# A change to a kernel

A Trainium2 kernel in raw Bass. Each change is traced through the code before it is run; then its result is given, and at the end why.

## The inputs

From the reference program:

~~~python
D_MODEL = 1024
BATCH = 1
SEQ = 512
DEPTH = 1
ATT_HEADS = 8
ATT_KV_HEADS = 2
ATT_HEAD_DIM = 64
ROT_DIM = ATT_HEAD_DIM // 4
ROPE_THETA = 500000.0
WINDOW = 128
ATT_BLOCK = 128
HG_HEADS = 4
HG_DIM = 128
HG_CHUNK = 64
ATT_WIDTH = ATT_HEADS * ATT_HEAD_DIM
KV_WIDTH = ATT_KV_HEADS * ATT_HEAD_DIM
HG_WIDTH = HG_HEADS * HG_DIM
MIX_WIDTH = ATT_WIDTH + HG_WIDTH
IN_SIZES = (ATT_WIDTH, KV_WIDTH, KV_WIDTH, HG_WIDTH, HG_WIDTH, HG_WIDTH, HG_WIDTH, HG_WIDTH)
IN_WIDTH = ATT_WIDTH + 2 * KV_WIDTH + 5 * HG_WIDTH
D_FF = 2816
FFN_RES_WEIGHT = 0.5
EPS = 1e-6
NEG_INF = -1e30
kernel_name = "hymba_swa_hgrn2_macaron_encoder"
_drawn_inputs = setup_inputs
def setup_inputs(seed: int = 0) -> dict:
    key = jax.random.key(seed)
    ks = jax.random.split(key, 24)
    f32 = jnp.float32
    def w(k, shape, fan_in):
        return jax.random.normal(k, shape, f32) * (fan_in ** -0.5)
    def gain(k, shape):
        return 1.0 + 0.02 * jax.random.normal(k, shape, f32)
    return {
        "x": jax.random.normal(ks[0], (BATCH, SEQ, D_MODEL), f32),
        "ffn1_pre_norm": gain(ks[1], (DEPTH, D_MODEL)),
        "ffn1_post_norm": gain(ks[2], (DEPTH, D_MODEL)),
        "ffn1_w_gate": w(ks[3], (DEPTH, D_MODEL, D_FF), D_MODEL),
        "ffn1_w_up": w(ks[4], (DEPTH, D_MODEL, D_FF), D_MODEL),
        "ffn1_w_down": w(ks[5], (DEPTH, D_FF, D_MODEL), D_FF),
        "mix_pre_norm": gain(ks[6], (DEPTH, D_MODEL)),
        "mix_post_norm": gain(ks[7], (DEPTH, D_MODEL)),
        "w_in": w(ks[8], (DEPTH, D_MODEL, IN_WIDTH), D_MODEL),
        "attn_sink": 0.5 * jax.random.normal(ks[9], (DEPTH, ATT_HEADS), f32),
        "attn_out_norm": gain(ks[10], (DEPTH, ATT_WIDTH)),
        "hgrn_lb_fwd": 0.1 * jax.random.normal(ks[11], (DEPTH + 1, HG_WIDTH), f32),
        "hgrn_lb_bwd": 0.1 * jax.random.normal(ks[12], (DEPTH + 1, HG_WIDTH), f32),
        "hgrn_out_norm": gain(ks[13], (DEPTH, HG_DIM)),
        "w_out": w(ks[14], (DEPTH, MIX_WIDTH, D_MODEL), MIX_WIDTH),
        "ffn2_pre_norm": gain(ks[15], (DEPTH, D_MODEL)),
        "ffn2_post_norm": gain(ks[16], (DEPTH, D_MODEL)),
        "ffn2_w_gate": w(ks[17], (DEPTH, D_MODEL, D_FF), D_MODEL),
        "ffn2_w_up": w(ks[18], (DEPTH, D_MODEL, D_FF), D_MODEL),
        "ffn2_w_down": w(ks[19], (DEPTH, D_FF, D_MODEL), D_FF),
    }
def setup_inputs(seed=0):
    import zlib
    import numpy as np
    out = dict(_drawn_inputs(seed))
    spreads = {}
    factors = {'ffn1_pre_norm': 3.014,
     'ffn1_post_norm': 4.543,
     'mix_post_norm': 11.357,
     'attn_sink': 8.0,
     'attn_out_norm': 55.595,
     'hgrn_lb_fwd': 153.344,
     'hgrn_lb_bwd': 32.487,
     'hgrn_out_norm': 95.633,
     'ffn2_pre_norm': 19.771,
     'ffn2_post_norm': 121.066}
    for name, (base, spread) in spreads.items():
        noise = np.random.default_rng([zlib.crc32(name.encode()), seed]).standard_normal(out[name].shape)
        drawn = base * np.exp(spread * noise) if base else spread * noise
        out[name] = __import__('jax').numpy.asarray(drawn.astype(out[name].dtype))
    for name, factor in factors.items():
        out[name] = (out[name] * factor).astype(out[name].dtype)
    return out
~~~

## The kernel

This version passes the check below. Parts that the changes do not touch are left out, as marked.

~~~python
import numpy as np
import concourse.bass as bass
from concourse import mybir
from contextlib import ExitStack
P = 128
TOK = 512
D = 1024
F = 2816
KD = D // P
KF = F // P
KP = KF // 2
TT = TOK // P
HQ, HKV, DH = 8, 2, 64
G = HQ // HKV
NH = 4
ROT = 16
THETA = 500000.0
WINDOW = 128
EPS = 1e-6
SCALE = DH ** -0.5
NSLOT = 4
TAIL = 4
BIG = 8e30
SLOT = KD * P
C_Q, C_K, C_V = 0, 512, 640
# ... lines 26 to 32 stand in the diff
N_DOWN = 2 * KP
FFN1 = 0
MIX = N_UP + N_DOWN
MIX_UNITS = 26
OUT = MIX + MIX_UNITS
# ... lines 38 to 45 stand in the diff
    counts = (3,) * 10 + (2,) + (1, 1, 1, 1, 1, 2, 1, 1, 1, 1, 1) + (0, 2, 1, 2, 1, 1, 1, 1, 1, 1, 1) + (1, 2, 1, 2, 1, 2, 1, 2, 0, 0, 0)
    parts = [(n, p) for n in range(4 + 3, MIX_UNITS) for p in range(4)]
    return parts[:8], [[parts.pop(8) for _ in range(c)] for c in counts]
def squares():
    out = [("x", 0, c) for c in range(TT)]
    out += [("y", 1, 0, c) for c in range(TT)]
    for c in range(TT):
        out += [("y", 1, 1, c), ("x", 1, c)]
    out += [("a", c) for c in range(TT)]
    for c in range(TT):
        out += [("y", 2, 0, c), ("y", 2, 1, c), ("x", 2, c)]
    out += [("y", 3, h, c) for h in range(2) for c in range(TT)]
    return out
def host_tables():
    pos = np.arange(TOK, dtype=np.float32)
    half = ROT // 2
    inv = np.exp(np.float32(-np.log(THETA)) * np.arange(half, dtype=np.float32) * np.float32(2.0 / ROT)).astype(np.float32)
    ang = (pos[:, None] * inv[None, :]).astype(np.float32).astype(np.float64)
    cos = np.ones((P, TOK), np.float32)
    sin = np.zeros((P, TOK), np.float32)
    for s in range(2):
        for d in range(half):
            a, b = s * DH + d, s * DH + half + d
            cos[a] = cos[b] = np.cos(ang[:, d])
            sin[a], sin[b] = -np.sin(ang[:, d]), np.sin(ang[:, d])
    ident = np.eye(P, dtype=np.float32)
    q = np.arange(P)[:, None]
    k = np.arange(3 * P)[None, :] - P
    band = np.where(np.abs(k - q) <= WINDOW, 0.0, -BIG).astype(np.float32)
    levels = []
    s = np.arange(P)
    for lv in range(7):
# ... lines 78 to 89 left out
def encoder_layer(nc, io, out):
# ... lines 91 to 93 left out
    with ctx:
        def sb(name, shape, dt=fp32, to=ctx):
            return to.enter_context(nc.sbuf_tensor(name, shape, dt))
        def sem(name):
            return ctx.enter_context(nc.semaphore(name))
        NV = 4 * NH + 1
        vec_rows = sb("vec_rows", [NV, P])
        vecs = sb("vecs", [P, NV])
        lbr = vecs[:, 0:4 * NH].rearrange("p (d r h) -> p d r h", d=2, r=2)
# ... lines 103 to 121 left out
        ps = [ctx.enter_context(nc.psum_tensor(f"ps{b}", [P, 512], fp32)) for b in range(8)]
        BC = ps[7]
        def place(*wanted):
            with ExitStack() as region:
                return [region.enter_context(nc.sbuf_tensor(n, s, d)) for n, s, d in wanted]
# ... lines 127 to 139 left out
        _, S = place(("to_S", [P, 85 * K + K // 2], fp32), ("S", [P, SRING, 3 * P], fp32))
# ... lines 141 to 144 left out
        HG = [Qh[:, 0, :]] + [W[:, 0, h, :] for h in range(1, NH)]
# ... lines 146 to 148 left out
        hgn = vecs[:, 4 * NH:NV]
# ... lines 150 to 155 left out
        second_full = [sem(f"second_full{j}") for j in range(G)]
# ... lines 157 to 159 left out
        weights_in, att_norm_in = sem("weights_in"), sem("att_norm_in")
        vecs_turned, lb_max, lb_exp = (sem(n) for n in ("vecs_turned", "lb_max", "lb_exp"))
        y_ready, squared, z_done, y_summed, root_y = (sem(n) for n in ("y_ready", "squared", "z_done", "y_summed", "root_y"))
        x_ready, root_x, xhat_ready, x_turned, xh_ready, xl_ready = (
            sem(n) for n in ("x_ready", "root_x", "xhat_ready", "x_turned", "xh_ready", "xl_ready"))
        gate_sig, gate_taken, up_scaled, h_ready = (sem(n) for n in ("gate_sig", "gate_taken", "up_scaled", "h_ready"))
        vchain, pchain = sem("vchain"), sem("pchain")
        wide_ready, wide_sig, wide_taken = (sem(n) for n in ("wide_ready", "wide_sig", "wide_taken"))
        proj_taken, proj_sig, decay_done = sem("proj_taken"), sem("proj_sig"), sem("decay_done")
        query_tanh = sem("query_tanh")
        keys_grown, keys_mixed = sem("keys_grown"), sem("keys_mixed")
        base_ready, gated, tree_ready = sem("base_ready"), sem("gated"), sem("tree_ready")
        scores_ready, scores_masked, scores_copied = sem("scores_ready"), sem("scores_masked"), sem("scores_copied")
        pv_done, o_copied = sem("pv_done"), sem("o_copied")
        rope_clear, rope_summed, rope_high, rope_done, va_turned, va_ready = (
            sem(n) for n in ("rope_clear", "rope_summed", "rope_high", "rope_done", "va_turned", "va_ready"))
        rot_in = [sem(f"rot_in{b}") for b in range(4)]
        o_squared, osq, oroot_ready, o_scaled, tree_grown = (
            sem(n) for n in ("o_squared", "osq", "oroot_ready", "o_scaled", "tree_grown"))
        out_gate_sig, out_gate_ready = sem("out_gate_sig"), sem("out_gate_ready")
        s_ready, s_max, s_exp, s_soft, e_ready = (
            sem(n) for n in ("s_ready", "s_max", "s_exp", "s_soft", "e_ready"))
        pt_ready, pt_even, pt_odd, att_pv_done, att_copied = (
            sem(n) for n in ("pt_ready", "pt_even", "pt_odd", "att_pv_done", "att_copied"))
        aroot_ready, att_mixed = sem("aroot_ready"), sem("att_mixed")
        turned_a, turned_o, o_gated, mixh_a, mixh_o, mixl_a, mixl_o = (
            sem(n) for n in ("turned_a", "turned_o", "o_gated", "mixh_a", "mixh_o", "mixl_a", "mixl_o"))
        stored = sem("stored")
        w_of = {s: (io[f"ffn{s}_w_gate"][0].rearrange("(k p) f -> p k f", p=P),
                    io[f"ffn{s}_w_up"][0].rearrange("(k p) f -> p k f", p=P),
                    io[f"ffn{s}_w_down"][0].rearrange("(k p) f -> p k f", p=P)) for s in (1, 2)}
        w_in = io["w_in"][0].rearrange("(k p) f -> p k f", p=P)
# ... lines 192 to 198 stand in the diff
        GATES = [n for n, u in enumerate(MIXU) if u[0] == "gate"]
        COPIED = [n for n, u in enumerate(MIXU) if u[0] in ("k", "v", "q")]
# ... lines 201 to 207 stand in the diff
            return beat - ATT_BEAT
        def att_item(i):
            return 0 <= i < ITEMS
        def keys_at(b):
            return max(b - 1, 0), 3 if 0 < b < TT - 1 else 2
        def copied(n):
            j = COPIED.index(n)
            return (TMP if j % 4 < 2 else AT01)[:, j % 2, :]
        def rot_home(n):
            return (KK[:, 0, 0, :] if MIXU[n][0] == "k" else QS[:, HKV * MIXU[n][1], :]).bitcast(fp32)
        def rot_count(n):
# ... lines 219 to 225 stand in the diff
        def chunk(c):
            return slice(c * P, (c + 1) * P)
        def half_k(h):
            return slice(4 * h, 4 * h + 4)
        def y_bank(s, c, h):
            return ps[(4, 2, 6, 4)[c] + h] if s == 2 else ps[(0 if h else 4) + c]
        def z_count(s, c, h):
            return 8 * (s - 1) + (2 * c + h if s == 2 else 4 * h + c) + 1
        def square_count(*what):
            return SQUARES.index(what) + 1
        def half_count(s, c, h):
            return 8 * s + 2 * c + h + 1
        def turn_bank(s, c, h):
            return y_bank(s, c, h) if s else ps[(2 if c == 1 else 4) + h]
        def wait_y(e, s, c, h):
            first = (None, FFN1, None, FFN2)[s]
            if s == 2:
                if c < TT - 1:
                    e.wait_ge(y_ready, 3 * (s - 1) + c + 1)
                else:
                    e.wait_ge(unit_used, OUT + KD)
            elif h == 0:
                e.wait_ge(unit_used, first + N_UP + KP)
            elif c < TT - 1:
                e.wait_ge(y_ready, 3 * (s - 1) + c + 1)
            else:
                e.wait_ge(unit_used, first + N_UP + N_DOWN)
        GOFF = [0, 0, 256, 384, 448, 480, 496, 504, 508]
        def whole_decay(h, lv):
            if lv == 0:
                return Fg[:, h % 2, :, :]
# ... lines 257 to 261 left out
        def _(sp):
# ... lines 263 to 268 left out
            def load_pair(n, j):
                sp.wait_ge(lo_done, n - NSLOT + 1)
                dst = raw[:, n % NSLOT, :].rearrange("p (k s d) -> p s k d", k=KD, s=HKV)
                for s, full in enumerate((raw_full[n % NSLOT], second_full[j])):
                    c = C_Q + (s * G + j) * DH
                    sp.dma_start(dst[:, s], w_in[:, :, c:c + DH]).then_inc(full, 16)
            def swap_rows(n):
                j = COPIED.index(n)
# ... lines 277 to 308 left out
            for u, unit in enumerate(MIXU):
# ... lines 310 to 316 left out
                elif unit[0] == "hi":
                    load(MIX + u, 0, w_in[:, unit[1]:unit[1] + 2, C_HI:C_HI + 4 * P])
                elif unit[0] == "gate":
                    load(MIX + u, 0, w_in[:, :, C_HG + unit[1] * P:C_HG + (unit[1] + 1) * P])
                else:
                    c = (C_HQ, C_HFF, C_HFB)[unit[2]] + unit[1] * P if unit[0] == "head" else {"k": C_K, "v": C_V}[unit[0]]
                    load(MIX + u, 0, w_in[:, :, c:c + P])
                if u - 6 in TURNED:
# ... lines 325 to 330 left out
            sp.wait_ge(pv_done, NH)
            sp.wait_ge(s_ready, ITEMS)
# ... lines 333 to 342 left out
        def _(pool):
# ... lines 344 to 363 left out
            def query_gate(h, d):
                b = h % 2
                pool.wait_ge(proj_sig, 3 * h + 2 + d)
# ... lines 367 to 385 left out
            for u in range(MIX_UNITS + 4):
                lo_by_parts(MIX + u)
                made = MIXU[u - 3] if 3 <= u < MIX_UNITS + 3 else ("none",)
                if made[0] == "head" and made[2]:
# ... lines 390 to 398 left out
        def _(act):
            def hi(n, quarter=0):
# ... lines 401 to 404 left out
                if OUT + 4 <= n < FFN2:
                    act.wait_ge(pv_done, NH)
                    act.wait_ge(s_ready, ITEMS)
                    to = EH[n - OUT - 4]
                elif FFN2 <= n < FFN2 + NSLOT:
                    act.wait_ge(unit_used, n - 2 * NSLOT + 1)
                elif n >= NSLOT:
# ... lines 412 to 419 left out
            def preload(func):
                nc.scalar.activation(small[:, 33 + loaded[0]:34 + loaded[0]], eps[:, :], func)
                loaded[0] += 1
# ... lines 423 to 450 left out
            def ffn(f, first):
                preload(ACT.Sigmoid)
                def sig(used, a):
                    act.wait_ge(unit_used, used)
                    nc.scalar.activation(SQX[:, a, :], ps[2 * a][:, :], ACT.Sigmoid).then_inc(gate_sig, 1)
# ... lines 456 to 465 left out
                preload(ACT.Sqrt)
# ... lines 467 to 472 left out
            for name in ("hgrn_lb_fwd", "hgrn_lb_bwd"):
                act.dma_start(vec_rows[row:row + 2 * NH, :], io[name].rearrange("r (h p) -> (r h) p", p=P)).then_inc(const_in, 16)
                row += 2 * NH
            act.dma_start(sink[:, :], io["attn_sink"][0].partition_broadcast(P)).then_inc(const_in, 16)
            act.dma_start(vec_rows[4 * NH:NV, :], io["hgrn_out_norm"]).then_inc(const_in, 16)
            act.wait_ge(set_up, 1)
            preload(ACT.Sqrt)
# ... lines 480 to 495 left out
            nc.scalar.activation(lbr, lbr, ACT.Exp).then_inc(lb_exp, 1)
# ... lines 497 to 519 left out
            preload(ACT.Sigmoid)
            def wide_sigmoid(c):
# ... lines 522 to 529 left out
                nc.scalar.activation(SQX[:, c % 2, :], ps[c][:, :], ACT.Sigmoid).then_inc(wide_sig, 1)
            def mix_keys(h, lv):
# ... lines 532 to 537 left out
                elif h:
# ... lines 539 to 545 left out
            def head_sigmoid(n):
                h, t = MIXU[n][1:]
                act.wait_ge(unit_used, MIX + n + 1)
                if t == 0:
                    q = Qh[:, h % 2, :]
                    nc.scalar.activation(q, ps[bank_of(n)][:, :], ACT.Tanh, scale=0.5).then_inc(query_tanh, 1)
                    act.wait_ge(query_tanh, h + 1)
                    nc.scalar.activation(q, q, ACT.Identity, bias=half_one[:, :], scale=0.5).then_inc(proj_sig, 1)
                else:
                    f, at = Fg[:, h % 2, t - 1, :], 4 * (t - 1) + h
                    nc.scalar.activation(f, ps[bank_of(n)][:, :], ACT.Tanh, scale=0.5).then_inc(proj_sig, 1)
                    act.wait_ge(proj_sig, 3 * h + t + 1)
                    nc.scalar.activation(f, f, ACT.Identity, bias=middle[:, at:at + 1], scale=reach[:, at:at + 1]).then_inc(decay_done, 1)
                    act.wait_ge(decay_done, 4 * h + 2 * t - 1)
                    if h >= 2:
                        act.wait_ge(pv_done, h - 1)
                    nc.scalar.activation(W[:, h % 2, (K_F, K_B)[t - 1], :], f, ACT.Identity, bias=ones[:, :], scale=-1.0)\
                        .then_inc(decay_done, 1)
# ... lines 564 to 567 left out
            for n in range(4, 7):
                ahead(MIX + n + 3)
                head_sigmoid(n)
            def copy_unit(n):
                j = COPIED.index(n)
                act.wait_ge(unit_used, MIX + n + 1)
                if j >= 4:
                    last = COPIED[j - 4]
                    if MIXU[last][0] == "v":
                        act.wait_ge(va_turned, 1)
                    else:
                        act.wait_ge(rope_summed, TURNED.index(last) + 1)
                nc.scalar.activation(copied(n), ps[bank_of(n)][:, :], ACT.Copy).then_inc(proj_taken, 1)
            def high_turned(n):
                r = TURNED.index(n)
                act.wait_ge(rope_summed, r + 1)
                bank = ps[bank_of(n)]
# ... lines 585 to 593 left out
            def out_gate_sigmoid(n):
# ... lines 595 to 600 left out
                nc.scalar.activation(SQX[:, 0, :], ps[bank_of(n)][:, :], ACT.Tanh, scale=0.5).then_inc(out_gate_sig, 1)
            def copy_scores(h, g):
# ... lines 603 to 606 left out
                nc.scalar.activation(SX[:, g - 8, w], ps[4 + (11 * h + g) % 2][:, w], ACT.Copy).then_inc(scores_copied, 1)
            def take_values(h):
                act.wait_ge(pv_done, h + 1)
                if h < NH - 1:
# ... lines 611 to 620 left out
            def exp(i):
# ... lines 622 to 626 left out
                nc.scalar.activation(w, w, ACT.Exp, bias=nm8[b % 2][:, n:n + 1], scale=-1.0,
                                     accum_out=l8[b % 2][:, n:n + 1]).then_inc(s_exp, 1)
                if n == HQ - 1:
                    act.wait_ge(e_ready, b + 1)
                    nc.scalar.activation(e8[b % 2], e8[b % 2], ACT.Exp).then_inc(s_soft, 1)
            def copy_weights(i):
                act.wait_ge(pt_ready, i + 1)
                if i >= 2:
                    act.wait_ge(att_pv_done, i - 1)
                else:
                    act.wait_ge(rope_summed, len(TURNED))
                w = slice(0, keys_at(i // HQ)[1] * P)
                nc.scalar.activation(PT[:, i % 2, w], ps[3][:, w], ACT.Copy).then_inc((pt_even, pt_odd)[i % 2], 1)
            def square_att(c):
                act.wait_ge(att_copied, c + 1)
                if c == TT - 1:
                    act.wait_ge(out_gate_ready, NH)
                square(AT[3] if c == 2 else SQX[:, 0, :], AT[c], 1.0, ass[:, c:c + 1], "a", c)
            def root_att(c):
                act.wait_ge(squared, square_count("a", c))
                nc.scalar.activation(aroot[:, c:c + 1], ass[:, c:c + 1], ACT.Sqrt, bias=eps[:, :], scale=1.0 / (HQ * DH))\
                    .then_inc(aroot_ready, 1)
            def high_att(c):
                act.wait_ge(turned_a, c + 1)
                act.wait_ge(unit_used, OUT)
                nc.scalar.activation(XH[:, 0:4, chunk(c)], turned_bank("a", c)[:, :].rearrange("p (k t) -> p k t", k=4),
                                     ACT.Copy).then_inc(mixh_a, 1)
            def high_o(h):
                act.wait_ge(o_gated, h + 1)
                act.wait_ge(unit_used, OUT)
                nc.scalar.activation(XH[:, 4 + h, :], turned_bank("o", h)[:, :], ACT.Copy).then_inc(mixh_o, 1)
            at = 7
            for n, p in FIRST:
# ... lines 660 to 666 stand in the diff
                if att_item(i - 2):
                    copy_weights(i - 2)
                if g < 7:
                    mix_keys(h, g)
                elif g >= 8:
                    copy_scores(h, g)
                for n in MADE[k - 3]:
# ... lines 674 to 679 stand in the diff
                    root_o(0, 3)
                    root_att(0)
                    root_att(1)
                if k == HIGH_BEAT:
                    high_att(0)
                for n in MADE[k]:
                    at = n + 1
                    if MIXU[n][0] == "head":
                        head_sigmoid(n)
                    elif MIXU[n][0] == "gate":
                        out_gate_sigmoid(n)
                    else:
                        copy_unit(n)
                if h and not g:
# ... lines 694 to 704 stand in the diff
            root_att(2)
            ahead(OUT + 5)
# ... lines 707 to 713 stand in the diff
            high_att(2)
            high_att(3)
            square_y(2, 0, 0)
            first_y(2, 0)
            first_x(2, 0)
            square_y(2, 1, 0)
            first_y(2, 1)
            first_x(2, 1)
            split_high(2, 0)
            square_y(2, 2, 0)
            first_y(2, 2)
            ahead(FFN2)
            first_x(2, 2)
            ahead(FFN2 + 1)
            split_high(2, 1)
            ahead(FFN2 + 3)
            square_y(2, 3, 0)
            first_y(2, 3)
            split_high(2, 2)
            first_x(2, 3)
            split_high(2, 3)
            ffn(1, FFN2)
            for c in range(TT):
                first_y(3, c)
        @block.tensor
        def _(pe):
            def three(dst, s, k, xh, xl, first, last):
                w = slice(k * P, (k + 1) * P)
                nc.tensor.matmul(dst, WH[:, s, w], xh, start=first, stop=False)
                nc.tensor.matmul(dst, WH[:, s, w], xl, start=False, stop=False)
                return nc.tensor.matmul(dst, WL[:, s, w], xh, start=False, stop=last)
# ... lines 745 to 748 left out
            def turn(s, c):
                for h in range(2):
# ... lines 751 to 755 left out
                    elif s == 2:
                        pe.wait_ge(x_ready, half_count(1, c, 1))
                        pe.wait_ge(squared, square_count("y", 2, 1, c))
                    elif c >= 2:
# ... lines 760 to 763 left out
            def warm(n):
                for _ in range(n):
                    nc.tensor.matmul(ps[0][:, 0:P], ident[:, :], ident[:, :], start=True, stop=True)
# ... lines 767 to 778 left out
            def first_units(f, first):
# ... lines 780 to 782 left out
                for part in range(2):
                    t = slice(part * 2 * P, (part + 1) * 2 * P)
                    for u in range(NSLOT):
# ... lines 786 to 791 left out
                        for k in range(KD):
                            mm = three(ps[u][:, t], (first + u) % NSLOT, k, XH[:, k, t], XL[:, k, t], not k, k == KD - 1)
                        if part:
                            mm.then_inc(unit_used, 1)
                        elif f and u == 1:
                            turn(s, 3)
                        elif not f and u < 2:
                            turn(s, 2 + u)
                            if u:
                                pe.wait_ge(const_in, CONST_IN)
                                nc.tensor.transpose(ps[6][:, 0:NV], vec_rows[:, :], ident[0:NV, 0:NV]).then_inc(vecs_turned, 1)
            def ffn(f, first):
                first_units(f, first)
                with pe.Fori(0, KF // 2 - 1) as i:
                    for a in range(2):
                        pe.wait_ge(up_scaled, i * 2 + (KF * f + a + 1))
                        for b in range(2):
                            whole(first + NSLOT + 2 * a + b, i, ps[2 * a + b])
# ... lines 810 to 817 left out
                for h in range(2):
                    for u in range(KP - TAIL * h):
# ... lines 820 to 822 left out
                        elif not u:
# ... lines 824 to 827 left out
                for c in range(TT):
                    for u in range(KP - TAIL, KP):
# ... lines 830 to 834 left out
                        elif u == KP - 1:
# ... lines 836 to 843 left out
            for h in range(2):
                mm = nc.tensor.matmul(ps[6 + h][:, :], SQ[0:1, 0, 0:P], TMP[0:1, h, :], start=True, stop=True)
# ... lines 846 to 851 left out
            def wide(n, k0, cs, last):
                s = n % NSLOT
                for c in cs:
                    for kk in range(2):
                        k, w = k0 + kk, slice(kk * TOK, (kk + 1) * TOK)
                        mm = three_rows(ps[c][:, :], XH[:, k, chunk(c)], XL[:, k, chunk(c)], WH[:, s, w], WL[:, s, w], not k, k == KD - 1)
# ... lines 858 to 865 left out
            def scores(h, g):
# ... lines 867 to 873 left out
                to = ps[4 + n % 2]
                if not g:
                    pe.wait_ge(base_ready, h + 1)
                elif g == 1:
# ... lines 878 to 885 left out
                elif g < 8:
# ... lines 887 to 889 left out
                elif g == 8:
# ... lines 891 to 895 left out
                elif g == 9:
# ... lines 897 to 918 left out
            def turn_unit(n):
                j = COPIED.index(n)
# ... lines 921 to 924 left out
            def bank_free(n):
# ... lines 926 to 928 left out
                elif not earlier:
                    pe.wait_ge(wide_taken, NARROW.index(n) + 1)
                elif earlier[0] in HEADED:
                    pe.wait_ge(proj_sig, HEADED.index(earlier[0]) + 1)
                elif earlier[0] in GATES:
                    pe.wait_ge(out_gate_ready, GATES.index(earlier[0]) + 1)
                elif earlier[0] in TURNED:
                    pe.wait_ge(rope_done, TURNED.index(earlier[0]) + 1)
                else:
                    pe.wait_ge(proj_taken, COPIED.index(earlier[0]) + 1)
            for u in range(4):
                pe.wait_ge(lo_done, MIX + u + 1)
                for c in range(2):
                    if not u:
                        pe.wait_ge(xl_ready, half_count(1, c, 1))
                    wide(MIX + u, 2 * u, (c,), TT)
                if u == 1:
                    turn(1, 3)
            for c in range(2, TT):
                pe.wait_ge(xl_ready, half_count(1, c, 1))
                for u in range(4):
                    wide(MIX + u, 2 * u, (c,), TT - 1)
            for n in range(4, 7):
                bank_free(n)
                whole(MIX + n, 0, ps[bank_of(n)])
            def att_score(i):
                b, n = divmod(i, HQ)
                k0, nk = keys_at(b)
                j, kv = n // 2, n % 2
                if i:
                    pe.wait_ge(s_max, i)
                else:
                    pe.wait_ge(rope_done, len(TURNED) - 1)
                if i < HQ:
                    pe.wait_ge(rope_done, 2 + j)
                for a in range(2):
                    mm = nc.tensor.matmul(ps[2][:, 0:nk * P], QS[:, n, chunk(b)], KK[:, kv, a, k0 * P:(k0 + nk) * P],
                                          start=not a, stop=a == 1)
                mm.then_inc(s_ready, 1)
            def att_turn(i):
                nk = keys_at(i // HQ)[1]
                pe.wait_ge(s_exp, i + 1)
# ... lines 971 to 977 stand in the diff
            def att_values(i):
                b, n = divmod(i, HQ)
                k0, nk = keys_at(b)
                pe.wait_ge((pt_even, pt_odd)[i % 2], copied_count(i))
# ... lines 982 to 989 stand in the diff
                                          VA[:, k0 + c, kv * DH:(kv + 1) * DH], start=not c, stop=c == nk - 1)
                mm.then_inc(att_pv_done, 1)
            def turn_att(c):
                pe.wait_ge(att_mixed, c + 1)
                if c == 0:
                    pe.wait_ge(out_gate_ready, 3)
                elif c == 1:
                    pe.wait_ge(mixl_o, 2)
                elif c == 2:
                    pe.wait_ge(mixl_a, 2)
                else:
                    pe.wait_ge(mixl_o, 4)
                for t in range(4):
                    mm = nc.tensor.transpose(turned_bank("a", c)[:, chunk(t)], AT[c][:, chunk(t)], ident[:, :])
                mm.then_inc(turned_a, 1)
            def turn_o(h):
                pe.wait_ge(o_scaled, h + 1)
                if h == 0:
                    pe.wait_ge(out_gate_ready, 4)
                elif h == 1:
                    pe.wait_ge(mixl_a, 1)
                elif h == 2:
                    pe.wait_ge(mixl_o, 1)
                else:
                    pe.wait_ge(mixl_o, 3)
                for c in range(TT):
                    mm = nc.tensor.transpose(turned_bank("o", h)[:, chunk(c)], OS[:, c, chunk(h)], ident[:, :])
                mm.then_inc(turned_o, 1)
            def out_tile(c, n):
                if not n:
                    pe.wait_ge(mixl_a, c + 1)
                    if c == 0:
                        pe.wait_ge(scores_copied, 3 * NH)
                    elif c == 1:
                        pe.wait_ge(s_max, ITEMS)
                        pe.wait_ge(pt_odd, ITEMS // 2)
                    elif c == 2:
                        pe.wait_ge(att_copied, TT)
                        pe.wait_ge(o_scaled, NH)
                    else:
                        pe.wait_ge(xl_ready, half_count(2, 0, 1))
                elif n >= 4:
# ... lines 1032 to 1037 left out
                    mm = three_rows(y_bank(2, c, h)[:, :], XH[:, n, chunk(c)], XL[:, n, chunk(c)], wh[:, f], wl[:, f], not n, n == KD - 1)
                if c == TT - 1:
                    mm.then_inc(unit_used, 1)
                elif n == KD - 1:
                    mm.then_inc(y_ready, 1)
            def part(n, p):
                if not p:
                    bank_free(n)
                quarter_unit(MIX + n, ps[bank_of(n)], p)
            for n, p in FIRST:
                part(n, p)
            for k in range(BEATS):
                i = item_at(k)
                if k == 10:
                    pe.wait_ge(wide_taken, TT)
                scores(*divmod(k, 11))
                if att_item(i):
                    att_score(i)
                for n in MADE[k - 2]:
                    if MIXU[n][0] == "v":
                        turn_unit(n)
                for n, p in BEAT[k]:
                    part(n, p)
                if k and not k % 11:
                    values(k // 11 - 1)
                if att_item(i - 1):
                    att_turn(i - 1)
                if att_item(i - 2):
                    att_values(i - 2)
                if k == TURN_BEAT:
                    turn_att(0)
                elif k == TURN_BEAT + 1:
# ... lines 1070 to 1083 stand in the diff
            turn_o(3)
            for n in range(4):
                out_tile(1, n)
            turn_att(2)
            out_tile(0, 6)
            out_tile(0, 7)
            turn_att(3)
            for n in range(4, 8):
                out_tile(1, n)
            for n in range(8):
                if n == 4:
                    turn(2, 0)
                out_tile(2, n)
            for n in range(8):
                if n == 4:
                    turn(2, 1)
                out_tile(3, n)
            ffn(1, FFN2)
        @block.vector
        def _(dve):
            steps = [0]
            def step(ins):
                ins.then_inc(vchain, 1)
                steps[0] += 1
                dve.wait_ge(vchain, steps[0])
            def scale_y(s, c, h):
                wait_y(dve, s, c, h)
                dve.wait_ge(squared, square_count("y", s, h, c))
                if (c, h) == (0, 0):
                    dve.wait_ge(weights_in, (None, 2, 4, 5)[s] * 16)
                four = "p (k t) -> p k t"
                y = y_bank(s, c, h)[:, :].rearrange(four, k=4)
# ... lines 1116 to 1131 left out
            def normed(s, c):
                dve.wait_ge(root_x, 4 * s + c + 1)
                step(nc.vector.reciprocal(stats[:, s, R_X, c:c + 1], stats[:, s, ROOT_X, c:c + 1]))
                for h in range(2):
# ... lines 1136 to 1138 left out
                    by = GQ[s][:, h, :] if s else ps[6 + h][:, :]
# ... lines 1140 to 1148 left out
            def ffn(f, first):
                hh, hl = hid[f]
                base = steps[0]
                with dve.Fori(0, KF // 2) as i:
                    for a in range(2):
# ... lines 1154 to 1156 left out
                        nc.vector.tensor_tensor(TMP[:, a, :], ps[2 * a][:, :], SQX[:, a, :], ALU.mult).then_inc(gate_taken, 1)
                        dve.wait_ge(gate_taken, n)
                        dve.wait_ge(unit_used, i * NSLOT + (first + 2 * a + 2))
                        nc.vector.tensor_tensor(SQ[:, a, :], ps[2 * a + 1][:, :], TMP[:, a, :], ALU.mult).then_inc(up_scaled, 1)
# ... lines 1161 to 1182 left out
            step(nc.vector.tensor_copy(vecs[:, :], ps[6][:, 0:NV]))
# ... lines 1184 to 1246 left out
            def diagonal(h):
# ... lines 1248 to 1250 left out
                nc.vector.tensor_tensor(SD[:, h % 2, :].rearrange("p (c t) -> p c t", c=TT),
                                        ps[4 + 11 * h % 2][:, :].rearrange("p (c t) -> p c t", c=TT),
                                        ident[:, :].unsqueeze(1).broadcast_to([P, TT, P]), ALU.mult).then_inc(scores_masked, 1)
            def take_level(h, lv):
                half = 1 << lv
                dve.wait_ge(scores_masked, 8 * h + 1 + lv)
                nc.vector.copy_predicated(SD[:, h % 2, :].rearrange("p (b s j) -> p s b j", s=2, j=half), masks[:, lv, :],
                                          ps[4 + (11 * h + 1 + lv) % 2][:, :]).then_inc(scores_masked, 1)
            def wide_values():
                for c in range(TT):
                    dve.wait_ge(wide_sig, c + 1)
                    nc.vector.tensor_tensor(V[:, c, :], ps[c][:, :], SQX[:, c % 2, :], ALU.mult).then_inc(wide_taken, 1)
            def turned(n):
# ... lines 1264 to 1267 left out
                j = COPIED.index(n)
                dve.wait_ge(proj_taken, j + 1)
                bank = ps[bank_of(n)]
                if TURNED.index(n):
                    dve.wait_ge(rope_summed, TURNED.index(n))
# ... lines 1273 to 1276 left out
            def low_turned(n):
                dve.wait_ge(rope_high, TURNED.index(n) + 1)
                bank = ps[bank_of(n)]
# ... lines 1280 to 1288 left out
                ins.then_inc(rope_done, 1)
            def out_gate(n):
# ... lines 1291 to 1294 left out
                nc.vector.scalar_tensor_tensor(out=HG[h], in0=SQX[:, 0, :], scalar=1.0, in1=ps[bank_of(n)][:, :],
# ... lines 1296 to 1298 left out
            def att_max(i):
                b, n = divmod(i, HQ)
                at, e, w = 0 if b else P, b % 2, keys_at(b)[1] * P
                if i >= SRING:
                    dve.wait_ge(pt_ready, i - SRING + 1)
                if b >= 2 and not n:
                    dve.wait_ge(s_soft, b - 1)
                dve.wait_ge(s_ready, i + 1)
                head = n % 2 * G + n // 2
                nc.vector.tensor_tensor_reduce(out=S[:, i % SRING, 0:w], in0=ps[2][:, 0:w], in1=band[:, at:at + w], scale=-SCALE,
                                               scalar=sink_less[:, head:head + 1], op0=ALU.add, op1=ALU.min,
                                               accum_out=nm8[e][:, n:n + 1]).then_inc(s_max, 1)
                if n == HQ - 1:
                    dve.wait_ge(s_max, i + 1)
                    sk = sink[:, :].rearrange("p (s j) -> p j s", s=HKV)
                    nc.vector.tensor_tensor(by_pair(e8[e]), sk, by_pair(nm8[e]), ALU.add).then_inc(e_ready, 1)
            def weights_sum(b):
                e = b % 2
                dve.wait_ge(s_soft, b + 1)
                dve.wait_ge(s_exp, HQ * (b + 1))
                step(nc.vector.tensor_tensor(r8[e], l8[e], e8[e], ALU.add))
                step(nc.vector.reciprocal(r8[e], r8[e]))
            def take_attention(b):
                e = b % 2
                dve.wait_ge(att_pv_done, HQ * (b + 1))
                if b == 3:
                    dve.wait_ge(squared, square_count("a", 2))
                heads = "p (s j d) -> p s j d"
                by = r8[e].rearrange("p (j s) -> p s j", s=HKV).unsqueeze(3).broadcast_to([P, HKV, G, DH])
                nc.vector.tensor_tensor(AT[b].rearrange(heads, s=HKV, j=G), ps[6][:, :].rearrange(heads, s=HKV, j=G), by,
                                        ALU.mult).then_inc(att_copied, 1)
# ... lines 1330 to 1343 left out
            def scale_o(h):
                o = OS[:, :, chunk(h)]
                if h < NH - 1:
                    dve.wait_ge(o_copied, h + 1)
                source = o if h < NH - 1 else BC[:, :].rearrange("p (c v) -> p c v", c=TT)
                nc.vector.tensor_tensor(o, source, orr[:, TT * h:TT * (h + 1)].unsqueeze(2).broadcast_to([P, TT, P]),
                                        ALU.mult).then_inc(o_scaled, 1)
            def gate_o(h):
                dve.wait_ge(turned_o, h + 1)
                t = turned_bank("o", h)[:, :]
                nc.vector.scalar_tensor_tensor(out=t, in0=t, scalar=hgn, in1=HG[h], op0=ALU.mult, op1=ALU.mult).then_inc(o_gated, 1)
            def low_o(h):
                dve.wait_ge(mixh_o, h + 1)
                nc.vector.tensor_tensor(XL[:, 4 + h, :], turned_bank("o", h)[:, :], XH[:, 4 + h, :].bitcast(fp32), ALU.subtract)\
                    .then_inc(mixl_o, 1)
            def low_att(c):
                dve.wait_ge(mixh_a, c + 1)
                nc.vector.tensor_tensor(XL[:, 0:4, chunk(c)], turned_bank("a", c)[:, :].rearrange("p (k t) -> p k t", k=4),
                                        XH[:, 0:4, chunk(c)].bitcast(fp32), ALU.subtract).then_inc(mixl_a, 1)
            nc.vector.memset(QS[:, :, :].bitcast(fp32), 0.0)
            nc.vector.memset(KK[:, 0, 0, :].bitcast(fp32), 0.0).then_inc(rope_clear, 1)
            wide_values()
            key_sum(0)
            dve.wait_ge(mix_in, MIX_IN)
            for k in range(BEATS):
                h, g = divmod(k, 11)
                i = item_at(k)
                if g == 0:
                    diagonal(h)
                elif g < 8:
                    grow(h, g - 1)
                    take_level(h, g - 1)
                elif g == 8:
# ... lines 1377 to 1390 stand in the diff
                    if n in GATES:
                        out_gate(n)
                if h and g == 2:
                    sum_o(h - 1)
                if k == TURN_BEAT - 3:
                    mix_attention(0)
                elif k == TURN_BEAT - 2:
                    invert_o(0, 3)
                    scale_o(0)
                elif k == TURN_BEAT:
                    mix_attention(1)
                elif k == TURN_BEAT + 1:
                    scale_o(1)
                if k == HIGH_BEAT:
                    low_att(0)
            gate_o(0)
            scale_o(2)
            low_o(0)
            gate_o(1)
            sum_o(3)
            low_o(1)
            invert_o(3, 4)
            scale_o(3)
            gate_o(2)
# ... lines 1415 to 1422 stand in the diff
            low_att(2)
            low_att(3)
            def take_y(c):
                scale_y(2, c, 0)
                sum_y(2, c)
                scale_y(2, c, 1)
            take_y(0)
            add_y(2, 0)
            normed(2, 0)
            take_y(1)
            add_y(2, 1)
            normed(2, 1)
            split_low(2, 0)
            take_y(2)
            add_y(2, 2)
            normed(2, 2)
            split_low(2, 1)
            take_y(3)
            add_y(2, 3)
            split_low(2, 2)
            normed(2, 3)
            split_low(2, 3)
            ffn(1, FFN2)
            for c in range(TT):
                scale_y(3, c, 1)
                add_y(3, c)
def kernel(**inputs):
    import concourse.bacc as bacc
    from concourse.bass_utils import run_bass_kernel_spmd
    nc = bacc.Bacc("TRN2", target_bir_lowering=False, num_devices=1)
    arrays = {name: np.ascontiguousarray(a) for name, a in inputs.items()}
    arrays.update(host_tables())
    io = {name: nc.dram_tensor(name, a.shape, mybir.dt.from_np(a.dtype), kind="ExternalInput").ap() for name, a in arrays.items()}
    out = nc.dram_tensor("out", (1, TOK, D), mybir.dt.float32, kind="ExternalOutput").ap()
# ... lines 1457 to 1459 left out
~~~

## The check

Each version is built for the chip and then run in the instruction-level simulator with its race detector on. The run must end, and the outputs must be finite and agree with the reference within bounds. A version can fail by a data race, a semaphore race, a deadlock, NaN or inf, wrong values, a read of memory that it has not written, or a refusal by the build. The simulator fills memory that was never written with NaN and refuses most reads of bytes that still belong to an earlier tile.

## Change 1, to the kernel above

~~~diff
--- before.py
+++ after.py
@@ -26,7 +26,7 @@
 C_HQ, C_HFF, C_HFB, C_HI, C_HG = 768, 1280, 1792, 2304, 2816
 ITEMS = TT * HQ
 BEATS = 11 * NH
-ATT_BEAT = 12
+ATT_BEAT = 8
 SRING = 3
 K_F, K_B, Q_F, Q_B = range(4)
 N_UP = 2 * KF
@@ -38,8 +38,8 @@
 FFN2 = OUT + KD
 def mixer_units():
     units = [("hi", 2 * k) for k in range(4)] + [("head", 0, t) for t in range(3)]
-    units += [("head", 1, t) for t in range(3)] + [("k",), ("v",)] + [("q", j) for j in range(G)]
-    for h in range(2, NH):
+    units += [("k",), ("v",)] + [("q", j) for j in range(G)]
+    for h in range(1, NH):
         units += [("head", h, t) for t in range(3)]
     return units + [("gate", h) for h in range(NH)]
 def mixer_beats():
@@ -192,7 +192,7 @@
         w_out = io["w_out"][0].rearrange("(k p) f -> p k f", p=P)
         MIXU = mixer_units()
         FIRST, BEAT = mixer_beats()
-        MADE = [[n for n, p in parts if p == 3] for parts in BEAT] + [[], [], [], []]
+        MADE = [[n for n, p in parts if p == 3] for parts in BEAT] + [[], [], [], [n for n, p in FIRST if p == 3]]
         NARROW = [n for n, u in enumerate(MIXU) if u[0] != "hi"]
         TURNED = [n for n, u in enumerate(MIXU) if u[0] in ("k", "q")]
         HEADED = [n for n, u in enumerate(MIXU) if u[0] == "head"]
@@ -201,7 +201,7 @@
         SQUARES = squares()
         def bank_of(n):
             i = NARROW.index(n)
-            return {11: 6, 12: 3}.get(i, i % 4 if i < 12 else i % 2)
+            return (0, 1, 2, 3, 0, 1, 2, 6, 3, 0, 1, 0)[i] if i < 12 else (i + 1) % 2
         def before_in_bank(n):
             return [m for m in NARROW if m < n and bank_of(m) == bank_of(n)][-1:]
         def item_at(beat):
@@ -219,7 +219,7 @@
             j = COPIED.index(n)
             return 4 * 16 * (len([m for m in COPIED[j % 4:j:4] if m in TURNED]) + 1)
         def turned_bank(kind, n):
-            return ps[{"a": (0, 0, 0, 1), "o": (1, 0, 1, 1)}[kind][n]]
+            return ps[{"a": (1, 1, 1, 0), "o": (0, 1, 0, 0)}[kind][n]]
         TURN_BEAT, HIGH_BEAT, ROOT_BEAT = 42, 43, 37
         def copied_count(i):
             return i // 2 + 1
@@ -660,7 +660,7 @@
                 if p == 3:
                     at = n + 1
                     ahead(MIX + at + 3)
-                    head_sigmoid(n)
+                    copy_unit(n)
             for k in range(BEATS):
                 h, g = divmod(k, 11)
                 i = item_at(k)
@@ -674,6 +674,8 @@
                     if n in TURNED:
                         high_turned(n)
                 ahead(MIX + min(at + 3, MIX_UNITS + 3))
+                if k == ATT_BEAT - 2:
+                    preload(ACT.Exp)
                 if att_item(i):
                     exp(i)
                 if k == ROOT_BEAT:
@@ -694,11 +696,9 @@
                     take_values(h - 1)
                 if att_item(i - 4) and (i - 4) % HQ == HQ - 1:
                     square_att((i - 4) // HQ)
-            copy_weights(ITEMS - 2)
             high_o(0)
             preload(ACT.Sqrt)
             take_values(NH - 1)
-            copy_weights(ITEMS - 1)
             ahead(OUT + 4)
             root_o(3, 4)
             high_o(1)
@@ -707,7 +707,6 @@
             high_o(2)
             high_att(1)
             ahead(OUT + 6)
-            square_att(3)
             ahead(OUT + 7)
             root_att(3)
             high_o(3)
@@ -971,7 +970,7 @@
                 if i:
                     pe.wait_ge((pt_even, pt_odd)[(i - 1) % 2], copied_count(i - 1))
                 else:
-                    pe.wait_ge(proj_sig, HEADED.index(NARROW[12]) + 1)
+                    pe.wait_ge(rope_done, len(TURNED))
                 for c in range(nk):
                     mm = nc.tensor.transpose(ps[3][:, chunk(c)], S[:, i % SRING, chunk(c)], ident[:, :])
                 mm.then_inc(pt_ready, 1)
@@ -982,8 +981,6 @@
                 j, kv = n // 2, n % 2
                 if b and not n:
                     pe.wait_ge(att_copied, b)
-                elif not i:
-                    pe.wait_ge(rope_done, len(TURNED))
                 head = kv * G + j
                 for c in range(nk):
                     mm = nc.tensor.matmul(ps[6][:, head * DH:(head + 1) * DH], PT[:, i % 2, chunk(c)],
@@ -1070,14 +1067,11 @@
                     turn_o(0)
             values(NH - 1)
             turn_o(1)
-            att_turn(ITEMS - 1)
             out_tile(0, 0)
             out_tile(0, 1)
-            att_values(ITEMS - 2)
             turn_o(2)
             out_tile(0, 2)
             out_tile(0, 3)
-            att_values(ITEMS - 1)
             turn_att(1)
             out_tile(0, 4)
             out_tile(0, 5)
@@ -1377,14 +1371,14 @@
                     grow(h, 7)
                 if att_item(i - 3) and (i - 3) % HQ == HQ - 1:
                     take_attention((i - 3) // HQ)
+                if att_item(i):
+                    att_max(i)
                 for n in MADE[k - 4]:
                     if n in TURNED:
                         low_turned(n)
                 for n in MADE[k - 2]:
                     if n in COPIED:
                         turned(n)
-                if att_item(i):
-                    att_max(i)
                 if att_item(i - 2) and (i - 2) % HQ == HQ - 1:
                     weights_sum((i - 2) // HQ)
                 for n in MADE[k - 1]:
@@ -1415,8 +1409,6 @@
             low_o(2)
             mix_attention(2)
             low_att(1)
-            weights_sum(3)
-            take_attention(3)
             gate_o(3)
             low_o(3)
             mix_attention(3)
~~~

### Trace

1. Hunks in order.
 - `ATT_BEAT` 12 → 8.
 - Unit order becomes hi 0-3, head0 4-6, k 7, v 8, q 9-12, head1 13-15, head2 16-18, head3 19-21, gates 22-25.
 - `MADE` ends with the units of FIRST.
 - `bank_of` and `turned_bank` are remapped over banks 0, 1, 2, 3 and 6.
 - FIRST on ACT calls `copy_unit`.
 - A `preload(ACT.Exp)` is added at beat 6.
 - ACT loses the tail `copy_weights(30)`, `copy_weights(31)` and `square_att(3)`.
 - `att_turn(0)` waits on `rope_done` 5, and `att_values(0)` loses that wait.
 - PE loses the tail `att_turn(31)` and `att_values(30/31)`.
 - On DVE `att_max` moves ahead of `low_turned`, and the tail `weights_sum(3)` and `take_attention(3)` go.

2. Beats by hand. FIRST holds 8 parts, units 7 and 8. The counts sum to 32+12+12+12 = 68, and 19 units × 4 = 76, so all parts are placed. A unit's last part falls at: 9 in beat 1, 10 in 2, 11 in 3, 12 in 5, 13 in 6, 14 in 7, 15 in 9, 16 in 10, 17 in 14, 18 in 17, 22 in 32, 25 in 40.

3. Negative indices. `MADE` has 48 entries, with [7, 8] at −1. `MADE[k - 2]` finds them at k=1, `MADE[k - 3]` at k=2 and `MADE[k - 4]` at k=3. At k=0 these give entries −2, −3 and −4, all empty. `MADE[k - 1]` at k=0 gives [7, 8], but only `if n in GATES` acts there. Each unit is handled once.

4. Banks. Units 4..15 take 0,1,2,3,0,1,2,6,3,0,1,0; from 16 on they alternate 1,0.
 - Unit 7 (bank 3) has no earlier unit and waits `wide_taken` 4, which `wide_values` reaches.
 - Unit 8 waits `proj_sig` 1, unit 9 waits 2, unit 10 waits 3.
 - Unit 12 (bank 3) waits `rope_done` 1, made by `low_turned(7)` on DVE beat 3; PE needs it in beat 4.
 - Unit 14 (bank 1) waits `rope_done` 2, from DVE beat 5; PE needs it in beat 6.
 - Units 15, 16 and 17 wait `proj_sig` 4, 5 and 6, from ACT beats 6, 7 and 9, for PE beats 8, 9 and 11.

5. Its own wait is `proj_taken` 2, which covers the read of the bank by ACT's `copy_unit(8)`. DVE handles v in beat 1, before its beat 2 `take_level` raises `scores_masked`. PE `scores(0, 4)` reuses the score bank of g=2 before unit 13 starts in beat 5. Its exact wait is left out, but that bank reuse needs the later DVE increment, and VectorE is strict FIFO by the Trainium skill's TensorE page. No printed fault.

6. Bank 6 for unit 11. With no earlier unit, the printed `elif not earlier` would ask `wide_taken` 8, while only 4 increments exist. Lines 926 to 928 hold a branch before it. In the old order unit 15 (index 11) was also alone in bank 6 and would have asked 12, so the hidden branch covers bank 6 in some form. Whether it tests the bank or the unit is not printed.

7. Attention start. `att_score(0)` on PE beat 8 waits `rope_done` 4, which DVE beat 7 gives through `low_turned(11)`. That also frees bank 2 (unit 10). DVE beat 8 `att_max(0)` needs `s_ready` 1. ACT beat 8 runs `high_turned(12)`, then `exp(0)`. PE beat 9 issues `att_score(1)` before `att_turn(0)`; DVE beat 9 runs `att_max(1)`, then `low_turned(12)`, giving `rope_done` 5. PE then writes bank 3 after unit 12 has left it. The lost wait in `att_values(0)` is dominated by this one, an earlier wait on the same PE queue, so bank 6 is free too.

8. Copy buffers. `COPIED` keeps its order. `copy_unit(11)` waits `rope_summed` 1 and `copy_unit(12)` waits `va_turned` 1, both from early beats. SP swaps unit 7 after loading unit 13, which needs `lo_done` through unit 9, thus unit 5 used. Swap 11 follows load 17, needing lo of 13, thus unit 9 used in beat 1. Swap 12 needs lo of 14, thus unit 10 used in beat 2. DVE wants them in beats 1, 5 and 7; no printed cycle.

9. Head 1 arrives late. ACT now makes its last decay in beat 9. PE beat 11 waits `base_ready` 2. Does any DVE instruction up to beat 8 need head 1? ACT beat 8 stops in `exp(0)` for `s_max` 1, which DVE gives only after `grow(0, 7)`. If `grow` held the next head's `key_sum`, ACT beat 9 and DVE beat 8 would wait on each other. The printed DVE code calls only `key_sum(0)`, ahead of the loop; the maker of the later sums is in omitted lines. This stays open and carries a real deadlock risk.

10. Head 1 counts. HEADED order is unchanged, so `proj_sig` 4, 5, 6 and `decay_done` 5..8 come from units 13-15 in order. Pool reaches `query_gate(1, 0)` at u=17, after lo of 17, so PE's unit 17 in beat 11 is not starved.

11. Attention end. Items 0..31 use beats 8..39. `att_turn(31)` is in beat 40, `copy_weights(31)` and `att_values(31)` in 41, `weights_sum(3)` in 41, `take_attention(3)` in 42, `square_att(3)` in 43. All fit 44 beats, so each removed tail call runs once inside. `take_attention(3)` waits for square a2 (ACT beat 35). `square_att(3)` waits `out_gate_ready` 4, made on DVE beat 41, so `SQX[:, 0]` is free.

12. Turned banks. Gates 22..25 sit in banks 1,0,1,0. `turn_att(0)` in bank 1 waits for gate 3; `turn_o(0)` in bank 0 for gate 4. Then `turn_o(1)` in 1 waits `mixl_a` 1, `turn_o(2)` in 0 waits `mixl_o` 1, `turn_att(1)` in 1 waits `mixl_o` 2, `turn_att(2)` in 1 waits `mixl_a` 2, `turn_o(3)` in 0 waits `mixl_o` 3, and `turn_att(3)` in 0 waits `mixl_o` 4. Each names the previous reader of its bank.

13. The preload writes one more column at `33 + loaded[0]` of `small`. Its width is left out; the operands are the same kind as the other preloads'.

14. S ring. `att_max(i)` waits `pt_ready` i−2, from `att_turn(i-3)` in PE beat i+6, two beats before use. The first S write follows `turned(12)` of beat 7, the same spacing after the last q as before.

15. Weighing. The printed waits close every remapped bank but bank 6, and every moved call. The riskiest new access is PE's write of bank 3 in `att_turn(0)`, closed by `pe.wait_ge(rope_done, len(TURNED))`. The open risks are the late head 1 key sum, the hidden bank 6 branch and the width of `small`; the first two would hang. The forecast is a pass with moderate confidence.

Verdict before the run: it passes the check (chance of passing: 60 in 100).

### Result

The version passed the check. It also gave the right result on a Trainium2 chip.

## Why change 1 passed

A near version failed with a data race:

~~~text
PsumBankConflict: PSUM bank conflict (core 0): DVE READ(ps0) and the earlier PE WRITE(ps0) both use PSUM bank 0, partitions 0-31, and nothing orders them: the earlier instruction is PE instruction #2818 and engine DVE is only synchronized with PE instructions through #2808.
Prior Instruction I-4206 :  PE Matmult out=[dt.float32@ps0_set+384:[[512, 128], [1, 128]]] in=[dt.float32@ident_set:[[128, 128], [1, 128]], dt.float32@AT01_set+384:[[1024, 128], [1, 128]]] start_tensor_calc=True stop_tensor_calc=True is_transpose=True tile_size=(128, 128) tile_position=(0, 0)  update:S[turned_a]++1
[cut]
~~~

From that version to this one:

~~~diff
--- before.py
+++ after.py
@@ -220,5 +220,5 @@
             return 4 * 16 * (len([m for m in COPIED[j % 4:j:4] if m in TURNED]) + 1)
         def turned_bank(kind, n):
-            return ps[{"a": (0, 0, 0, 1), "o": (1, 0, 1, 1)}[kind][n]]
+            return ps[{"a": (1, 1, 1, 0), "o": (0, 1, 0, 0)}[kind][n]]
         TURN_BEAT, HIGH_BEAT, ROOT_BEAT = 42, 43, 37
         def copied_count(i):
~~~

The new `bank_of` gives units 16 and up `(i + 1) % 2`, so the gate units 22 to 25 sit in banks 1, 0, 1, 0. Before, they sat in 0, 1, 0, 1. The turn waits did not change. `turn_att(0)` waits `out_gate_ready` 3, which proves only that DVE has finished reading gate 2 (unit 24, now bank 1). `turn_o(0)` waits for 4, which covers gate 3 (unit 25, now bank 0). The new `turned_bank` sends the first to bank 1 and the second to bank 0, so each wait covers the last gate in its bank. The later turns follow the same swap.

The near version kept `"a": (0, 0, 0, 1)`. There `turn_att(0)` wrote bank 0 after a wait that does not cover gate 3. The message names a PE transpose into ps0 that updates `turned_a`, and an unordered DVE read of ps0. The DVE read is likely `out_gate(25)`, which takes `in1=ps[bank_of(n)]`; the message does not print that instruction. The old mapping was safe in the passing kernel because gate 2 then sat in bank 0.

The rule comes from the message and agrees with the Trainium skill's PSUM page: two engines must be ordered on a shared bank and quadrant.

The trace in hindsight. The forecast was right. Step 12 decided it: it matches gates in banks 1, 0, 1, 0 with waits 3 and 4, and follows every later turn. Step 15 ranks bank 3 in `att_turn(0)` as the riskiest access, while the near run broke in bank 0. 

The pass settles the doubts of steps 6, 9 and 13, which rested on left-out lines: the bank 6 branch of `bank_free`, the place of head 1's key sum, and the width of `small`. None stopped the run. Step 5 partly rested on a left-out wait of `scores`; no race was reported there. No second fault was claimed.

To carry over. When a change permutes which PSUM bank each unit uses, recompute for every later user of those banks whether its unchanged semaphore count still covers the last reader of the bank it now writes.
